# A change to a kernel

A Trainium2 kernel in Tile for eight cores. Each change is traced through the code before it is run; then its result is given, and at the end why.

## The inputs

From the reference program:

~~~python
D_MODEL = 1024
BATCH = 1
SEQ = 512
DEPTH = 2
GRID_W = 64
CTX_LEN = 256
N_MIXERS = 2
N_ATTN_LAYERS = (DEPTH + 1) // 2
N_SSM_LAYERS = DEPTH // 2
HEAD_DIM = 128
N_HEADS = D_MODEL // HEAD_DIM
N_KV_HEADS = 2
KV_REP = N_HEADS // N_KV_HEADS
Q_BLOCK = 128
ROPE_THETA = 10000.0
SSM_GROUP = 16
SSM_GROUPS = D_MODEL // SSM_GROUP
SSM_STATE = 64
STEP_MIN = 1e-3
STEP_MAX = 1e-1
D_FF = 2816
CONV_W = 3
N_MOD = 6
EPS = 1e-6
kernel_name = "hybrid_attn_s5_convffn_dit"
~~~

The reference program's inputs, by name, type and shape, before any split over the cores:

~~~text
x: bfloat16 [1, 512, 1024]
c: bfloat16 [1, 1024]
ctx: bfloat16 [1, 256, 1024]
c_ctx: bfloat16 [1024]
w_mod: bfloat16 [2, 1024, 6144]
b_mod: bfloat16 [2, 6144]
g_pre_mix: bfloat16 [2, 1024]
g_post_mix: bfloat16 [2, 1024]
g_pre_ffn: bfloat16 [2, 1024]
g_post_ffn: bfloat16 [2, 1024]
w_qkv: bfloat16 [1, 1024, 1536]
q_norm_g: bfloat16 [1, 128]
k_norm_g: bfloat16 [1, 128]
w_o: bfloat16 [1, 1024, 1024]
ssm_lambda_re: bfloat16 [1, 2, 64, 64]
ssm_lambda_im: bfloat16 [1, 2, 64, 64]
ssm_log_step: bfloat16 [1, 2, 64]
ssm_b_re: bfloat16 [1, 2, 64, 64, 16]
ssm_b_im: bfloat16 [1, 2, 64, 64, 16]
ssm_c_re: bfloat16 [1, 2, 64, 16, 64]
ssm_c_im: bfloat16 [1, 2, 64, 16, 64]
ssm_d: bfloat16 [1, 1024]
w_glu_a: bfloat16 [1, 1024, 1024]
w_glu_b: bfloat16 [1, 1024, 1024]
w_up: bfloat16 [2, 1024, 5632]
conv_w: bfloat16 [2, 3, 5632]
conv_b: bfloat16 [2, 5632]
w_down: bfloat16 [2, 2816, 1024]
~~~

## The kernel

This version passes the check below. Parts that the changes do not touch are left out, as marked.

~~~python
import math
import numpy as np
import concourse.bass as bass
from concourse import mybir
F32 = mybir.dt.float32
F16 = mybir.dt.float16
BF = mybir.dt.bfloat16
I32 = mybir.dt.int32
ACT = mybir.ActivationFunctionType
ALU = mybir.AluOpType
AX = mybir.AxisListType
GROUPS = [list(range(8))]
CORES = ("core_a", "core_b", "hbm")
EPS = 1e-6
KT = 8
NCTX, NLAT = 32, 64
FW = (128, 128, 96)
CTX, LAT = 0, 1
NS = (NCTX, NLAT)
def input_shard_spec():
    return {
        "c": (None, CORES),
# ... lines 23 to 34 left out
def _consts():
    f16 = np.float16
    ident = np.eye(128, dtype=f16)
    rot = np.zeros((128, 128), f16)
# ... lines 39 to 46 left out
    col = np.tile(np.arange(64, dtype=np.float32), 8)
# ... lines 48 to 54 left out
    c32 = np.concatenate([np.tile(pf[None], (64, 1)), np.tile(pb[None], (64, 1))]).astype(np.float32)
    return np.ascontiguousarray(c16), np.ascontiguousarray(c32)
class K:
    def __init__(self, tc, ins, out):
        self.tc, self.nc, self.ins, self.out = tc, tc.nc, ins, out
        self.uid = 0
        self.ut = {}
        self.pl, self.uid_mm = None, 0
        self.L = None
    def sync(self, inst, other):
        self.tc.add_manual_dep(
            inst.ins, other.ins.name,
            mybir.DependencyInfo(mybir.DependencyClass.Sync, mybir.DependencyReason.DATA), reason="gate")
    def table(self, name):
        self.nc.scalar.preload_act_table_set(name)
    def act(self, out, in_, func, **kw):
        return self.nc.scalar.activation(out, in_, func, **kw)
    def t(self, shape, dt, name, tag=None, pool=None, **kw):
        self.uid += 1
        pool = pool or self.sb
        return pool.tile(shape, dt, name=f"{name}_{self.uid}", tag=tag or f"{name}_{self.uid}", **kw)
    def rt(self, shape, dt, tag, pool=None):
        self.uid += 1
        return (pool or self.rot_pool).tile(shape, dt, name=f"{tag}_{self.uid}", tag=tag, bufs=2)
    def e2(self, shape, dt):
        self.uid += 1
        return self.E.tile(shape, dt, name=f"e2_{self.uid}", tag="e2", bufs=4)
    def ps(self):
        self.uid += 1
        if self.pl is not None and self.uid_mm % 7 >= 3:
            p = self.pl.tile([128, 512], F32, name=f"mx_{self.uid}", tag="mx", bufs=4)
        else:
            p = self.pp.tile([128, 512], F32, name=f"mm_{self.uid}", tag="mm", bufs=3)
        self.uid_mm += 1
        return p
    def ps2(self):
        self.uid += 1
        return self.pe.tile([128, 1024], F32, name=f"pair_{self.uid}", tag="pair", bufs=2)
    def psx(self):
        self.uid += 1
        return self.pp.tile([128, 512], F32, name=f"pre_{self.uid}", tag="pre", bufs=1)
    def psk(self):
        return self.ps()
    def coll(self, out, in_, kind, pat):
        with self.tc.collective(replica_groups=GROUPS, shared_outs=[out], sems=1) as cc:
            (r,) = cc.sems
            i = cc.remote_dma_broadcast_einops(out, in_, remote_sem=r, **{kind: pat})
            cc.wait_inc(r, i, acquire=[out])
    def block(self, outs):
        return self.tc.collective(replica_groups=GROUPS, shared_outs=outs, sems=len(outs))
    def send(self, cc, i, out, in_, kind):
        pat = {"repeat": "R p f -> S p R f", "rearrange": "R p S f -> S p R f"}[kind]
        n = cc.remote_dma_broadcast_einops(out, in_, remote_sem=cc.sems[i], **{kind: pat})
        cc.wait_inc(cc.sems[i], n, acquire=[out])
    def warm(self, n):
        p = self.psx()
        for _ in range(n):
            self.nc.tensor.matmul(p[:], lhsT=self.ones[:], rhs=self.wtile[:], start=True, stop=True)
    def allgather(self, out, in_):
        self.coll(out, in_, "repeat", "R p f -> S p R f")
    def alltoall(self, out, in_):
        self.coll(out, in_, "rearrange", "R p S f -> S p R f")
    def evac(self, i, out, in_):
        if i % 2 == 0:
            return self.nc.vector.tensor_copy(out, in_)
        return self.act(out, in_, ACT.Identity)
    def run(self):
        tc, nc = self.tc, self.nc
        E = mybir.EngineType
        with tc.sbuf_pool(name="sb", bufs=1) as self.sb, tc.sbuf_pool(name="rot", bufs=2) as self.rot_pool, \
                tc.psum_pool(name="pp", bufs=1) as self.pp, \
                tc.manual_schedule(engines={E.PE, E.DVE, E.Activation, E.SP, E.Pool}):
          with tc.sbuf_pool(name="early", bufs=1) as self.E, tc.psum_pool(name="pe", bufs=1) as self.pe:
            self.setup()
            self.entry()
            self.qkv()
            V, P = nc.vector, nc.gpsimd
            self.products(P, (2,))
            self.weights_sum(1)
            for b in range(2):
                for r in range(2):
                    self.turn_weights(b, r)
            next(self.bc)
            self.warm(3)
            self.wo(LAT)
            self.drain(self.bc)
            self.gather_h(CTX)
            bl = self.boundary(LAT, self.pwo[LAT], self.PM[0, 0], self.G[0, 1], self.S[0, 1], 0)
            next(bl)
            self.products(V, (3,), (0,))
            for g in range(4):
                self.kernel(g)
            self.drain(bl)
            self.gather_h(LAT)
            self.table("silu_and_others")
          with tc.sbuf_pool(name="late", bufs=1, reuse_waits="tile") as self.L, \
                  tc.psum_pool(name="pl", bufs=1, reuse_waits="tile") as self.pl:
            up = self.ffn_up(0, CTX)
            self.drain(up)
            self.mod_gemv(1, 0, 6, self.wm1)
            self.mod_send()
            self.products(V, (3,), (1,))
            self.weights_sum(2)
            for r in range(2):
                self.turn_weights(2, r)
            up = self.ffn_up(0, LAT)
            next(up)
            self.ffn_down(0, CTX)
            next(up)
            self.drain(up)
            self.table("natural_log_exp_and_others")
            self.products(V, (3,), (2, 3))
            self.weights_sum(3)
            self.scan_coefficients()
            self.ffn_down(0, LAT)
            for r in range(2):
                self.turn_weights(3, r)
            for g in range(4, 8):
                self.kernel(g)
            self.toeplitz()
            self.mod_finish()
            self.U = self.t([64, 8, 16, 16], F16, "U", tag="ds", bufs=2, pool=self.L)
            nc.vector.memset(self.U[:], 0.0)
            for s in (CTX, LAT):
                self.ffn_end(0, s)
            self.table("silu_and_others")
            self.ssm()
            self.table("natural_log_exp_and_others")
            self.glu_end()
            self.table("silu_and_others")
            self.warm(9)
            self.drain(self.ffn_up(1, LAT))
            self.warm(8)
            self.table("natural_log_exp_and_others")
            self.ffn_down(1, LAT)
            self.ffn_end(1, LAT)
    def drain(self, g):
        for _ in g:
            pass
    def load(self, out, in_, gate=None, eng=None):
        d = (eng or self.nc.sync).dma_start(out=out, in_=in_)
        if gate is not None:
            self.sync(d, gate)
        return d
    def setup(self):
        nc, ins, t = self.nc, self.ins, self.t
# ... lines 201 to 203 left out
        self.H = H = (slice(0, 64), slice(64, 128))
        aq, gq = nc.scalar, nc.gpsimd
        self.ones = t([128, 128], BF, "ones")
        nc.vector.memset(self.ones[:], 1.0)
        self.wtile = t([128, 512], BF, "wtile")
        nc.vector.memset(self.wtile[:], 0.0)
        self.eps = t([128, 3], F32, "eps")
        for i, v in enumerate((EPS, 16 * EPS, math.pi / 2)):
            nc.vector.memset(self.eps[:, i:i + 1], v)
        self.cvec = t([128, 2], BF, "cvec")
        self.load(self.cvec[:, 0:1], ins["c_ctx"].rearrange("(p f) -> p f", f=1), eng=aq)
        self.load(self.cvec[:, 1:2], ins["c"].rearrange("o (p f) -> p (o f)", f=1), eng=aq)
        wm0 = self.wm0 = t([128, 6144], BF, "wm0", tag="wm")
        self.load(wm0[:, 0:2048], ins["w_mod"][0][:, 0:2048])
        self.lst = t([128, 8], BF, "lst")
        self.lam = t([128, 2, 8], BF, "lam")
        self.c32 = t([128, n32.shape[1]], F32, "c32", pool=self.E)
        for d in range(2):
            for i, nm in enumerate(("ssm_lambda_im", "ssm_lambda_re")):
                self.load(self.lam[H[d], 1 - i, :], ins[nm][0][d].rearrange("g n -> n g"), eng=gq)
        for d in range(2):
            self.load(self.lst[H[d], :], ins["ssm_log_step"][0][d:d + 1, :].to_broadcast([64, 8]), eng=gq)
        self.c16 = t([128, 352], F16, "c16")
        self.load(self.c16[:], k16[:, 0:352])
        xo = t([96, 1024], BF, "xo", pool=self.E)
        self.xo = [xo[64:96, :], xo[0:64, :]]
        for s, nm in ((LAT, "x"), (CTX, "ctx")):
            self.load(self.xo[s], ins[nm][0][bass.ds(pid * NS[s], NS[s]), :])
        self.load(self.c32[:], k32[:])
        vr1 = t([96, 128], BF, "vr1", pool=self.E)
        self.load(vr1[:], ins["b_mod"].rearrange("l (m p) -> (l m) p", p=128))
        vr2 = t([67, 128], BF, "vr2", pool=self.E)
        for j, nm in enumerate(("g_pre_mix", "g_post_mix", "g_pre_ffn", "g_post_ffn")):
            self.load(vr2[16 * j:16 * j + 16, :], ins[nm].rearrange("l (k p) -> (l k) p", p=128))
        for j, nm in enumerate(("q_norm_g", "k_norm_g", "ssm_d")):
            self.load(vr2[64 + j:65 + j, :], ins[nm][:, :])
        self.ident, self.rotm, self.perm = (self.c16[:, a:b] for a, b in ((0, 128), (128, 256), (256, 352)))
        self.rope = t([128, 1024], F16, "rope", pool=self.E)
        self.cos, self.sin = self.rope[:, 0:512], self.rope[:, 512:1024]
        self.k16 = k16
        self.vr1, self.vr2 = vr1, vr2
    def columns_mm(self):
        nc = self.nc
        p = self.pcol = self.ps()
        nc.tensor.matmul(p[:, 0:96], lhsT=self.vr1[:], rhs=self.ident[0:96, 0:96], start=True, stop=True)
        nc.tensor.matmul(p[:, 128:195], lhsT=self.vr2[:], rhs=self.ident[0:67, 0:67], start=True, stop=True)
    def columns_copy(self):
        nc, t, p = self.nc, self.t, self.pcol
        self.bT = t([128, 2, 6, 8], F32, "bT")
        nc.vector.tensor_copy(self.bT[:].rearrange("p l m k -> p (l m k)"), p[:, 0:96])
        self.gT = t([128, 67], F32, "gT")
        nc.vector.tensor_copy(self.gT[:], p[:, 128:195])
        self.gq = t([128, 2], F32, "gq")
        nc.vector.tensor_scalar(self.gq[:, 0:1], self.gT[:, 64:65], 128 ** -0.5, None, ALU.mult)
        nc.vector.tensor_copy(self.gq[:, 1:2], self.gT[:, 65:66])
        self.gd = self.gT[:, 66:67]
    def g(self, kind, l):
        o = 16 * kind + 8 * l
        return self.gT[:, o:o + 8]
    def load_qk(self, gate):
        ins, t, pid = self.ins, self.t, self.pid
# ... lines 265 to 269 left out
        H = self.H
# ... lines 271 to 275 left out
        nc, ins, t, pid, H = self.nc, self.ins, self.t, self.pid, self.H
# ... lines 277 to 282 left out
        self.wu, self.wd = [], []
        self.load_ffn(0, gate)
        self.wm1 = self.t([128, 6144], BF, "wm1", tag="wm")
# ... lines 286 to 293 left out
        ins, t, pid = self.ins, self.t, self.pid
# ... lines 295 to 298 left out
        wd = t([128, 3, 1024], BF, "wd", tag="wd")
# ... lines 300 to 303 left out
    def conv_cols(self):
        nc = self.nc
        self.cv = self.t([128, 48], F32, "cv")
        p = self.psx()
        nc.tensor.matmul(p[:, 0:48], lhsT=self.vr3[:], rhs=self.ident[0:48, 0:48], start=True, stop=True)
        nc.vector.tensor_copy(self.cv[:], p[:, 0:48])
    def entry(self):
        nc, t, H = self.nc, self.t, self.H
        V = nc.vector
# ... lines 313 to 315 left out
        self.G, self.S, self.PM = {}, {}, {}
# ... lines 317 to 322 left out
        W = t([128, 3, 8], F32, "ssw", pool=self.E)
        self.warm(8)
        self.mod_gemv(0, 0, 2, self.wm0)
        g = self.mod_send()
        self.load_qk(g)
        self.act(dt[:], self.lst[:], ACT.Exp)
        V.tensor_mul(W[:, 0], self.lam[:, 0], dt[:])
        V.tensor_mul(W[:, 1], self.lam[:, 1], dt[:])
        self.reduce_angle(W[:, 1], W[:, 1], 8)
        self.reduce_angle(W[:, 2], W[:, 1], 8, 16.0)
        rbs, xr, px = [], [], []
        for s in range(2):
            n = NS[s]
            p = self.ps()
            o = (64, 0)[s]
            for k in range(KT):
                nc.tensor.matmul(p[:, k * n:(k + 1) * n], lhsT=self.xo[s][:, 128 * k:128 * k + 128], rhs=self.ident[o:o + n, o:o + n], start=True, stop=True)
            px.append(p)
        self.columns_mm()
        sqs = [self.rt([128, KT * n], BF, "bsq%d" % n) for n in NS]
        for s in range(2):
            self.act(sqs[s][:], px[s][:, 0:KT * NS[s]], ACT.Square)
        for s in range(2):
            rbs.append(self.stat(sqs[s], NS[s]))
        b = lambda i, w: W[:, i].unsqueeze(2).to_broadcast([128, 8, w])
        c = lambda a, w: self.c32[:, a:a + w].unsqueeze(1).to_broadcast([128, 8, w])
        mag = self.mag = t([128, 8, 34], F32, "mag")
        ang = self.ang = t([128, 2, 8, 82], F32, "ang")
        f0, f1 = (ang[:, i].rearrange("p b c -> p (b c)") for i in range(2))
        V.tensor_tensor(mag[:], b(0, 34), c(0, 34), ALU.mult)
        V.tensor_tensor(ang[:, 0, :, 0:34], b(1, 34), c(0, 34), ALU.mult)
        V.tensor_tensor(ang[:, 0, :, 34:82], b(2, 48), c(34, 48), ALU.mult)
        self.S_rot, self.C_rot = ang[:, 0, :, 34:82], ang[:, 1, :, 34:82]
        self.columns_copy()
        for s in range(2):
            n = NS[s]
            a = self.rt([128, KT * n], F16, "zm%d" % n)
            V.tensor_tensor(a[:].rearrange("p (k n) -> p k n", n=n), px[s][:, 0:KT * n].rearrange("p (k n) -> p k n", n=n), rbs[s][:].unsqueeze(1).to_broadcast([128, KT, n]), ALU.mult)
            xr.append(a)
        self.reduce_angle(f0, f0, 656)
        self.x = [t([128, KT * n], F32, "x0", tag="x%d" % s, bufs=2) for s, n in enumerate(NS)]
        self.act(mag[:], mag[:], ACT.Exp)
        self.table("silu_and_others")
        for s in range(2):
            self.act(self.x[s][:], px[s][:, 0:KT * NS[s]], ACT.Identity)
        self.mod_finish()
        G, S = self.G[0, 0], self.S[0, 0]
        self.ev = [t([128, 8, KT * n], F16, "ev", tag="ev%d" % s) for s, n in enumerate(NS)]
        with self.block([self.ev[0][:], self.ev[1][:]]) as cc:
            for s in range(2):
                n = NS[s]
                v3 = lambda a: a.rearrange("p (k n) -> p k n", n=n)
                bk = lambda a: a[:, s, :].unsqueeze(2).to_broadcast([128, KT, n])
                h = t([128, KT, n], F16, "h", tag="h%d" % s, bufs=2)
                V.tensor_tensor(v3(xr[s][:]), v3(xr[s][:]), bk(G), ALU.mult)
                V.tensor_tensor(h[:], v3(xr[s][:]), bk(S), ALU.add)
                self.send(cc, s, self.ev[s][:], h[:].rearrange("p k n -> p (k n)"), "repeat")
        inside = 1.0 - 4e-7
        self.act(f1, f0, ACT.Abs)
        self.act(f0, f0, ACT.Sin, scale=inside)
        self.act(f1, f1, ACT.Sin, scale=-inside, bias=self.eps[:, 2:3])
        self.output_matrix()
        self.table("natural_log_exp_and_others")
        self.warm(8)
        self.pole_powers()
    def mod_gemv(self, l, m0, m1, wm):
        nc = self.nc
        p = self.psx()
        pv = p[:, 0:(m1 - m0) * 16].rearrange("p (c s) -> p c s", s=2)
        for c in range((m1 - m0) * 8):
            o = (m0 * 8 + c) * 128
            nc.tensor.matmul(pv[:, c, :], lhsT=wm[:, o:o + 128], rhs=self.silu[:], start=True, stop=True)
        self.pend = (l, m0, m1, pv)
    def mod_send(self):
        nc, t = self.nc, self.t
        l, m0, m1, pv = self.pend
        nm = m1 - m0
        mine = t([128, 2, nm * 8], F32, "modp")
        cp = nc.vector.tensor_copy(mine[:], pv.rearrange("p c s -> p s c"))
        every = t([128, 8, 2 * nm * 8], F32, "mode", tag="mode")
        self.allgather(every[:], mine[:].rearrange("p s c -> p (s c)"))
        self.pend = (l, m0, m1, every)
        return cp
    def mod_finish(self):
        nc, t = self.nc, self.t
        l, m0, m1, every = self.pend
        nm = m1 - m0
        red = t([128, 2, nm, 8], F32, "modr")
        nc.vector.reduce_sum(red[:].rearrange("p s m k -> p (s m k)"), every[:].rearrange("p r f -> p f r"), axis=AX.X)
        for s in range(2):
            nc.vector.tensor_add(self.modT[:, l, s, m0:m1, :], red[:, s], self.bT[:, l, m0:m1, :])
        if m0 <= 1 < m1:
            self.pre_vec(l, 0)
        if m0 <= 4 < m1:
            self.pre_vec(l, 1)
        for i, m in ((0, 2), (1, 5)):
            if m0 <= m < m1:
                pm = self.PM[l, i] = t([128, 2, 8], F32, "PM")
                for s in range(2):
                    nc.vector.tensor_mul(pm[:, s], self.modT[:, l, s, m, :], self.g(1 + 2 * i, l))
    def pre_vec(self, l, i):
        nc = self.nc
        g = self.G[l, i] = self.t([128, 2, 8], F32, "G")
        for s in range(2):
            nc.vector.scalar_tensor_tensor(g[:, s], self.modT[:, l, s, 3 * i + 1, :], 1.0, self.g(2 * i, l), ALU.add, ALU.mult)
        self.S[l, i] = self.modT[:, l, :, 3 * i, :]
    def rsqrt(self, out, in_, scale, eps=0):
        P = in_.shape[0]
        w = in_.shape[1]
        ln = self.e2([P, w], F32) if w >= 256 else self.rt([P, w], F32, "ln%d" % w)
        self.act(ln[:], in_, ACT.Ln, scale=scale, bias=self.eps[0:P, eps:eps + 1])
        return self.act(out, ln[:], ACT.Exp, scale=-0.5)
    def qkv(self):
# ... lines 436 to 438 left out
        def proj(s, which, p):
            n = NS[s]
            ev = self.ev[s][:].rearrange("p r (k n) -> p r k n", n=n)
            for k in range(KT):
                i = nc.tensor.matmul(p[:, 0:8 * n].rearrange("p (r n) -> p r n", n=n), lhsT=self.wqkv[:, k, which, :], rhs=ev[:, :, k, :], start=(k == 0), stop=(k == KT - 1))
            return i
        vt = t([128, 768], BF, "vt", pool=self.E)
        def values(s):
            p = self.ps()
            proj(s, 2, p)
            o, w = (0, 256) if s == CTX else (256, 512)
            self.act(vt[:, o:o + w], p[:, 0:w], ACT.Identity)
        def turn_values(a, b):
            if True:
                p = self.ps()
                for j in range(a, b):
                    nc.tensor.matmul(p[:, 128 * (j - a):128 * (j - a) + 128], lhsT=vt[:, 128 * j:128 * j + 128], rhs=self.ident, start=True, stop=True)
                self.evac(1 if a else 0, self.v[:, a:b, :].rearrange("p a b -> p (a b)"), p[:, 0:128 * (b - a)])
        def square(p):
            sq = self.rt([128, 512], BF, "sq", self.E)
            self.act(sq[:], p, ACT.Square)
            return sq
        def stat(sq):
            p2 = self.ps()
            nc.tensor.matmul(p2[:], lhsT=self.ones[:], rhs=sq[:], start=True, stop=True)
            rb = self.e2([128, 512], F32)
            self.rsqrt(rb[:], p2[:], 1.0 / 128)
            return rb
        def norm(p, which, rb, N):
            qn = t([128, N], F16, "qn", pool=self.E)
            nc.vector.scalar_tensor_tensor(qn[:], p, self.gq[:, which:which + 1], rb, ALU.mult, ALU.mult)
            return qn
# ... lines 471 to 480 left out
        def diag(m):
            nc.vector.reciprocal(m[:, 2:3], m[:, 1:2])
            dg = self.rt([128, 128], F16, "dgp", self.E)
            nc.vector.tensor_scalar(dg[:], self.ident, m[:, 2:3], None, ALU.mult)
            return dg
        def soften(pr, m, p):
            self.act(pr, p, ACT.Exp, bias=m[:, 0:1], accum_out=m[:, 1:2])
        send = [t([128, 8, n], BF, "os", pool=self.E) for n in NS]
        self.orecv = [t([128, 8, n], BF, "or") for n in NS]
        pc = self.ps()
        self.bulk(proj(CTX, 1, pc[:, 0:256]))
        proj(CTX, 0, pc[:, 256:512])
        sc = square(pc[:, 0:512])
        values(CTX)
        rc = stat(sc)
        self.kT[CTX] = norm(pc[:, 0:256], 1, rc[:, 0:256], 256)
        self.qT[CTX] = norm(pc[:, 256:512], 0, rc[:, 256:512], 256)
        turn_values(0, 2)
        self.input_matrix()
        self.products(nc.gpsimd, (0,))
        pl = [self.ps2(), self.ps2()]
        proj(LAT, 1, pl[0][:, 0:512])
        sk = square(pl[0][:, 0:512])
        psc = self.psx()
        mc = [self.rt([128, 3], F32, "mx", self.E) for _ in range(2)]
        cs = [slice(256 * i, 256 * i + 256) for i in range(2)]
        prc = t([128, 512], F16, "prc", pool=self.E)
        for i in range(2):
            nc.tensor.matmul(psc[:, cs[i]], lhsT=self.qT[CTX][:, 128 * i:128 * i + 128], rhs=self.kT[CTX][:], start=True, stop=True)
        proj(LAT, 0, pl[1][:, 0:512])
        for i in range(2):
            nc.vector.tensor_reduce(mc[i][:, 0:1], psc[:, cs[i]], axis=AX.X, op=ALU.max, negate=True)
# ... lines 513 to 530 left out
        def scores(i):
            q = self.qT[LAT][:, 128 * i:128 * i + 128]
            p = sp[i] = self.ps2()
            nc.tensor.matmul(p[:, 256:512], lhsT=q, rhs=self.kT[CTX][:], start=True, stop=True)
            nc.tensor.matmul(p[:, 512:1024], lhsT=q, rhs=self.kT[LAT][:], start=True, stop=True)
        def peak(i):
            m = ms[i] = self.rt([128, 3], F32, "mx", self.E)
            nc.vector.tensor_reduce(m[:, 0:1], sp[i][:, 256:1024], axis=AX.X, op=ALU.max, negate=True)
        def turn(i, dg):
            pts[i] = [self.ps(), self.ps()]
            for j in range(6):
                nc.tensor.matmul(pts[i][j // 3][:, 128 * (j % 3):128 * (j % 3) + 128], lhsT=prs[i][:, 128 * j:128 * j + 128], rhs=dg[:], start=True, stop=True)
# ... lines 543 to 549 left out
        def copy_out(i, j):
            if i not in pTs:
                pTs[i] = self.rt([128, 6, 128], F16, "pT", self.E)
            self.evac(j, pTs[i][:, 3 * j:3 * j + 3, :].rearrange("p a b -> p (a b)"), pts[i][j][:, 0:384])
        def mix(i):
            p = po[i] = self.psx()
            for kt in range(6):
                nc.tensor.matmul(p[:, 0:128], lhsT=self.v[:, kt, :], rhs=pTs[i][:, kt, :], start=(kt == 0), stop=(kt == 5))
        def leave(i):
            self.act(send[LAT][:, 2 * i:2 * i + 2, :].rearrange("p a b -> p (a b)"), po[i][:, 0:128], ACT.Identity)
        pTs, po = {}, {}
        scores(0)
        scores(1)
        peak(0)
        mix_ctx()
        self.mod_gemv(0, 2, 6, self.wm0)
        cp = self.mod_send()
        self.load(self.wm1[:], self.ins["w_mod"][1], cp)
        self.products(nc.gpsimd, (1,))
        for i in range(6):
            if i < 4:
                pr = prs[i] = self.rt([128, 768], F16, "pr", self.E)
                soften(pr[:], ms[i], sp[i][:, 256:1024])
            if 1 <= i < 5:
                copy_out(i - 1, 1)
# ... lines 575 to 582 left out
            if i < 2:
                scores(i + 2)
            if i < 4:
                turn(i, dg)
            if 1 <= i < 5:
                mix(i - 1)
            if i == 3:
                self.weights_sum(0)
        self.alltoall(self.orecv[LAT][:], send[LAT][:])
        self.mod_finish()
        self.pwo = [None, None]
        self.wo(CTX)
        self.conv_cols()
        self.bc = self.boundary(CTX, self.pwo[CTX], self.PM[0, 0], self.G[0, 1], self.S[0, 1], 0)
    def wo(self, s):
        nc = self.nc
        n = NS[s]
        p = self.ps()
        for m in range(8):
            for k in range(KT):
                self.wo_last = nc.tensor.matmul(p[:, m * n:(m + 1) * n], lhsT=self.wo_w[:, k, 128 * m:128 * m + 128], rhs=self.orecv[s][:, k, :], start=(k == 0), stop=(k == KT - 1))
        self.pwo[s] = p[:, 0:8 * n]
    def stat(self, sq, n, eps=0):
        nc = self.nc
        p = self.ps()
        for k in range(KT):
            nc.tensor.matmul(p[:, 0:n], lhsT=self.ones[:], rhs=sq[:, k * n:(k + 1) * n], start=(k == 0), stop=(k == KT - 1))
        rb = self.rt([128, n], BF, "rstd%d" % n)
        self.rsqrt(rb[:], p[:, 0:n], 1.0 / 1024, eps)
        return rb
    def boundary(self, s, z, PM, G, S, eps):
        nc, t = self.nc, self.t
        n = NS[s]
        v3 = lambda a: a.rearrange("p (k n) -> p k n", n=n)
        bk = lambda a: a[:, s, :].unsqueeze(2).to_broadcast([128, KT, n])
        bt = lambda a: a.unsqueeze(1).to_broadcast([128, KT, n])
        sq = self.rt([128, KT * n], BF, "bsq%d" % n)
        self.act(sq[:], z, ACT.Square)
        zm = self.rt([128, KT * n], BF, "zm%d" % n)
        nc.vector.tensor_tensor(v3(zm[:]), v3(z), bk(PM), ALU.mult)
        rb = self.stat(sq, n, eps)
        nc.vector.tensor_tensor(v3(zm[:]), v3(zm[:]), bt(rb[:]), ALU.mult)
        xn = t([128, KT * n], F32, "xn", tag="x%d" % s, bufs=2)
        nc.vector.tensor_add(xn[:], self.x[s][:], zm[:])
        self.x[s] = xn
        sq2 = self.rt([128, KT * n], BF, "bsq%d" % n)
        self.act(sq2[:], xn[:], ACT.Square)
        yield 1
        xg = self.rt([128, KT * n], BF, "zm%d" % n)
        nc.vector.tensor_tensor(v3(xg[:]), v3(xn[:]), bk(G), ALU.mult)
        rb2 = self.stat(sq2, n)
        nc.vector.tensor_tensor(v3(xg[:]), v3(xg[:]), bt(rb2[:]), ALU.mult)
        self.h = t([128, KT, n], F16, "h", tag="h%d" % s, bufs=2)
        nc.vector.tensor_tensor(self.h[:], v3(xg[:]), bk(S), ALU.add)
    def gather_h(self, s):
        n = NS[s]
        ev = self.t([128, 8, KT * n], F16, "ev", tag="ev%d" % s)
        self.allgather(ev[:], self.h[:].rearrange("p k n -> p (k n)"))
        self.ev[s] = ev
    def ffn_up(self, l, s):
        nc, t = self.nc, self.t
        n = NS[s]
        N = 8 * n
        ev = self.ev[s][:].rearrange("p r (k n) -> p r k n", n=n)
        ut = self.ut[s] = t([128, 3, N], BF, "ut", tag="ut%d" % s)
        todo = []
        def gate(ft, ys):
            w = FW[ft]
            sl = self.rt([128, N], F32, "sl")
            self.act(sl[0:w], ys[0][0:w], ACT.Silu)
            nc.gpsimd.tensor_mul(ut[0:w, ft, :], sl[0:w], ys[1][0:w])
        for ft in range(3):
            w = FW[ft]
            ys = []
            for h in (1, 0):
                p = self.ps()
                for k in range(KT):
                    mm = nc.tensor.matmul(p[0:w, 0:N].rearrange("p (r n) -> p r n", n=n), lhsT=self.wu[l][:, k, h, 128 * ft:128 * ft + w], rhs=ev[:, :, k, :], start=(k == 0), stop=(k == KT - 1))
                    if l == 0 and s == LAT and ft == 0 and h == 1 and k == 0:
                        self.late_loads(mm)
                col = lambda tap: self.cv[0:w, 24 * h + 8 * ft + tap:24 * h + 8 * ft + tap + 1]
                y = self.rt([128, N], F32, "y%d" % h)
                self.act(y[0:w], p[0:w, 0:N], ACT.Identity, scale=col(3 * l + 1), bias=col(6 + l))
                nc.vector.scalar_tensor_tensor(y[0:w, 1:N], p[0:w, 0:N - 1], col(3 * l), y[0:w, 1:N], ALU.mult, ALU.add)
                nc.vector.scalar_tensor_tensor(y[0:w, 0:N - 1], p[0:w, 1:N], col(3 * l + 2), y[0:w, 0:N - 1], ALU.mult, ALU.add)
                ys.append(y)
            if ft:
                gate(ft - 1, prev)
            prev = ys
            if ft < 2:
                yield ft
        gate(2, prev)
    def late_loads(self, gate):
        ins, t = self.ins, self.t
        self.wg = []
        for nm in ("w_glu_b", "w_glu_a"):
            w = t([128, 8, 1024], BF, "wg", **(dict(tag="w16") if nm == "w_glu_a" else dict(pool=self.L)))
            src = ins[nm][0].rearrange("(k p) n -> p k n", p=128)
            for h in range(2):
                self.load(w[:, 4 * h:4 * h + 4], src[:, 4 * h:4 * h + 4], gate)
            self.wg.insert(0, w)
    def ffn_down(self, l, s):
        nc, t = self.nc, self.t
        n = NS[s]
        N = 8 * n
        rec = [t([128, 8, 4 * n], BF, "dr", tag="dr%d" % s, bufs=2, pool=self.L) for _ in range(2)]
        with self.block([rec[0][:], rec[1][:]]) as cc:
            for half in range(2):
                send = t([128, 8, 4, n], BF, "ds", tag="ds", bufs=2, pool=self.L)
                for mm in range(4):
                    m = 4 * half + mm
                    p = self.ps()
                    for ft in range(3):
                        w = FW[ft]
                        nc.tensor.matmul(p[:, 0:N], lhsT=self.wd[l][0:w, ft, 128 * m:128 * m + 128], rhs=self.ut[s][0:w, ft, :], start=(ft == 0), stop=(ft == 2))
                    self.evac(mm, send[:, :, mm, :], p[:, 0:N].rearrange("p (r n) -> p r n", n=n))
                self.send(cc, half, rec[half][:], send[:].rearrange("p r m n -> p r (m n)"), "rearrange")
        if l == 0 and s == CTX:
            self.rec = {}
        self.rec[s] = rec
    def ffn_end(self, l, s):
        nc, t = self.nc, self.t
        n = NS[s]
        p = self.ps()
        for half in range(2):
            for r in range(8):
                nc.tensor.matmul(p[:, half * 4 * n:(half + 1) * 4 * n], lhsT=self.ident, rhs=self.rec[s][half][:, r, :], start=(r == 0), stop=(r == 7))
        if l == 0:
            if s == CTX:
                self.u = []
            self.drain(self.boundary(s, p[:, 0:8 * n], self.PM[0, 1], self.G[1, 0], self.S[1, 0], 0))
            u = t([128, 8, n], F16, "u", pool=self.L)
            self.alltoall(u[:], self.h[:])
            self.u.append(u)
            return
        v3 = lambda a: a.rearrange("p (k n) -> p k n", n=n)
        z = p[:, 0:8 * n]
        sq = self.rt([128, KT * n], BF, "bsq%d" % n)
        self.act(sq[:], z, ACT.Square)
        zm = self.rt([128, KT * n], BF, "zm%d" % n)
        nc.vector.tensor_tensor(v3(zm[:]), v3(z), self.PM[1, 1][:, s, :].unsqueeze(2).to_broadcast([128, KT, n]), ALU.mult)
        rb = self.stat(sq, n)
        xb = self.rt([128, KT * n], BF, "bsq%d" % n)
        allx = [t([64, 8, 512], BF, "allx", tag=tg) for tg in ("w16", "wm")]
        out = self.out[0].rearrange("(r t) d -> t r d", r=8)
        with self.block([a[:] for a in allx]) as cc:
            for half in range(2):
                h = slice(256 * half, 256 * half + 256)
                nc.vector.tensor_tensor(v3(zm[:, h]), v3(zm[:, h]), rb[:].unsqueeze(1).to_broadcast([128, 4, n]), ALU.mult)
                nc.vector.tensor_add(xb[:, h], self.x[s][:, h], zm[:, h])
                p = self.ps()
                for k in range(4):
                    kk = 4 * half + k
                    nc.tensor.matmul(p[0:64, 128 * k:128 * k + 128], lhsT=xb[:, kk * n:(kk + 1) * n], rhs=self.ident, start=True, stop=True)
                fin = self.rt([64, 512], BF, "sl")
                self.evac(1, fin[:], p[0:64, :])
                self.send(cc, half, allx[half][:], fin[:], "repeat")
        for half in range(2):
            nc.sync.dma_start(out=out[:, :, 512 * half:512 * half + 512], in_=allx[half][:])
    def reduce_angle(self, out, in_, w, m=1.0):
        V = self.nc.vector
        k = self.t([128, w], F32, "pk", pool=self.E)[:]
        V.tensor_scalar(k, in_, m / (2 * math.pi), 12582912.0, ALU.mult, ALU.add)
        V.tensor_scalar(k, k, 12582912.0, 2 * math.pi, ALU.subtract, ALU.mult)
        V.scalar_tensor_tensor(out, in_, m, k, ALU.mult, ALU.subtract)
    def pole_powers(self):
        nc, t, H = self.nc, self.t, self.H
        V = nc.vector
        PW = self.PW = t([128, 2, 8, 34], F32, "PW")
        V.tensor_mul(PW[:, 0], self.mag[:], self.ang[:, 1, :, 0:34])
        V.tensor_mul(PW[:, 1], self.mag[:], self.ang[:, 0, :, 0:34])
        f = self.f = t([128, 8, 8], F32, "ff")
        a_re, a_im, den, nr, fr, fi, t1, t2 = (f[:, i] for i in range(8))
        for d in range(2):
            V.tensor_copy(f[H[d], 0:2], PW[H[d], :, :, (1, 16)[d]])
        lre, lim = self.lam[:, 0], self.lam[:, 1]
        V.tensor_mul(t1, lre, lre)
        V.tensor_mul(t2, lim, lim)
        V.tensor_scalar(nr, a_re, -1.0, None, ALU.add)
        V.tensor_add(den, t1, t2)
        V.tensor_mul(t1, nr, lre)
        V.reciprocal(den, den)
        V.tensor_mul(t2, a_im, lim)
        V.tensor_mul(fi, a_im, lre)
        V.tensor_add(fr, t1, t2)
        V.tensor_mul(t1, nr, lim)
        V.tensor_mul(fr, fr, den)
        V.tensor_sub(fi, fi, t1)
        V.tensor_mul(fi, fi, den)
    def input_matrix(self):
        t, raw, H = self.t, self.raw, self.H
        V = self.nc.vector
        bx = self.rt([128, 2, 2, 8, 16], F32, "y0")
        BX = self.BX = t([128, 2, 2, 8, 16], F16, "BX")
        for i in range(2):
            for r in range(2):
                V.tensor_tensor(bx[:, i, r], raw[:, r], self.f[:, 4 + i].unsqueeze(2).to_broadcast([128, 8, 16]), ALU.mult)
        V.tensor_sub(BX[:, 0, 0], bx[:, 0, 0], bx[:, 1, 1])
        V.tensor_add(BX[:, 0, 1], bx[:, 0, 1], bx[:, 1, 0])
        V.tensor_copy(BX[:, 1, 1], BX[:, 0, 0])
        V.tensor_scalar(BX[:, 1, 0], BX[:, 0, 1], -1.0, None, ALU.mult)
        BZ = self.BZ = t([128, 2, 2, 8, 16], F16, "BZ")
        V.memset(BZ[:], 0.0)
        for d in range(2):
            V.tensor_copy(BZ[H[d], d], BX[H[d], 0])
    def output_matrix(self):
        nc = self.nc
        CX = self.CX = self.t([128, 2, 2, 8, 16], F16, "CX")
        p = self.psx()
        for r in range(2):
            nc.tensor.matmul(p[:, 128 * r:128 * r + 128], lhsT=self.crow[:, r].rearrange("p a b -> p (a b)"), rhs=self.ident, start=True, stop=True)
        for (i, r), q, sg in (((0, 0), 0, 1.0), ((0, 1), 1, -1.0), ((1, 0), 1, -1.0), ((1, 1), 0, -1.0)):
            self.act(CX[:, i, r].rearrange("p a b -> p (a b)"), p[:, 128 * q:128 * q + 128], ACT.Identity, scale=sg)
        self.Kall = self.t([16, 8, 496], F16, "Kall")
        self.Wc = self.t([128, 2, 8, 18, 16], F16, "Wc")
        self.WT = self.t([128, 2, 8, 2, 128], F16, "WT")
        self.q = {}
    def products(self, eng, chunks, which=range(4)):
        for b in chunks:
            gs = slice(2 * b, 2 * b + 2)
            for w in which:
                X, r = (self.CX, self.BX)[w // 2], w % 2
                a, n = ((0, 18), (18, 16))[w // 2]
                self.q[b, w] = []
                for i in range(2):
                    q = self.t([128, 2, 18, 16], F16, "q", tag="q", bufs=16)
                    eng.tensor_tensor(q[:, :, 0:n], X[:, i, r][:, gs, :].unsqueeze(2).to_broadcast([128, 2, n, 16]), self.PW[:, i, gs, a:a + n].unsqueeze(3).to_broadcast([128, 2, n, 16]), ALU.mult)
                    self.q[b, w].append(q)
    def weights_sum(self, b):
        for r in range(2):
            q = self.q[b, r]
            self.nc.vector.tensor_tensor(self.Wc[:, r, 2 * b:2 * b + 2], q[0][:], q[1][:], ALU.add)
    def turn_weights(self, b, r):
        p = self.psk()
        q = self.q[b, 2 + r]
        for g in range(2):
            for h in range(2):
                for i in range(2):
                    self.nc.tensor.matmul(p[:, 128 * (2 * g + h):128 * (2 * g + h) + 128], lhsT=q[i][:, g, 8 * h:8 * h + 8, :].rearrange("p a b -> p (a b)"), rhs=self.ident, start=(i == 0), stop=(i == 1))
        self.act(self.WT[:, r, 2 * b:2 * b + 2].rearrange("p a b c -> p (a b c)"), p[:], ACT.Identity)
    def kernel(self, g):
        p = self.psk()
        for lo, hi, terms in ((0, 240, ((1, 32),)), (240, 256, ((1, 272), (0, 0))), (256, 496, ((0, 16),))):
            mm = [(d, o, r) for d, o in terms for r in range(2)]
            for i, (d, o, r) in enumerate(mm):
                self.nc.tensor.matmul(p[0:16, lo:hi], lhsT=self.BZ[:, d, r, g, :], rhs=self.Wc[:, r, g].rearrange("p a b -> p (a b)")[:, o:o + hi - lo], start=(i == 0), stop=(i == len(mm) - 1))
        self.act(self.Kall[:, g, :], p[0:16, 0:496], ACT.Identity)
    def scan_coefficients(self):
        V, H = self.nc.vector, self.H
        D0 = self.D0 = self.t([128, 2, 2, 4, 48], F32, "D0")
        for d, i in ((0, 16), (1, 1)):
            for r in range(2):
                for b in range(2):
                    V.tensor_copy(D0[H[d], b, r], self.mag[H[d], 4 * b:4 * b + 4, i:i + 1].to_broadcast([64, 4, 48]))
        V.memset(D0[:].rearrange("p a b c d -> p (a b c) d")[:, :, 0:1], 0.0)
    def toeplitz(self):
        M = self.M = self.t([128, 8, 512], F16, "ev", tag="ev1")[:].rearrange("p a (b c) -> p (a b c)", b=2).rearrange("p (h g c) -> p h g c", h=2, g=8)
        for j in range(16):
            self.load(M[(j % 8) * 16:(j % 8) * 16 + 16, j // 8], self.Kall[:, :, (15 - j) * 16:(15 - j) * 16 + 256])
    def ssm(self):
        nc, t, H = self.nc, self.t, self.H
        V = nc.vector
        uc, ul = (u[:].rearrange("p a b -> p (a b)") for u in self.u)
        U = self.U
        e = 0
        for u, q in ((uc, slice(0, 16)), (ul, slice(32, 64))):
            u3 = u.rearrange("p (q j) -> p q j", j=16)
            for jb in range(4):
                p = self.ps()
                for jj in range(4):
                    last = nc.tensor.matmul(p[q, 128 * jj:128 * jj + 128], lhsT=u3[:, :, 4 * jb + jj], rhs=self.ident, start=True, stop=True)
                self.evac(e, U[q, :, 4 * jb:4 * jb + 4, :].rearrange("p g j c -> p j g c"), p[q].rearrange("p (j g c) -> p j g c", g=8, c=16))
                e += 1
        self.load_ffn(1, last)
        ub = t([128, 8, 2, 96], F16, "ub", tag="dr1", bufs=2, pool=self.L)
        for gb in range(4):
            p = self.ps()
            for gg in range(2):
                for h in range(2):
# ... lines 862 to 864 left out
        Y = t([32, 16, 8, 16], BF, "Y", tag="ds", bufs=2, pool=self.L)
# ... lines 866 to 901 left out
        def states(b, ha, hb):
            gs = slice(4 * b, 4 * b + 4)
            for r, op in ((0, ALU.subtract), (1, ALU.add)):
                for d in range(2):
                    o = St[H[d], r, gs, :] if d == 0 else St[H[d], r, gs, ::-1]
                    V.tensor_tensor(o, ha[H[d], r], hb[H[d], 1 - r], op)
# ... lines 908 to 922 left out
        py = self.ps()
# ... lines 924 to 951 left out
    def glu_end(self):
        self.drain(self.boundary(LAT, self.z2[:], self.PM[1, 0], self.G[1, 1], self.S[1, 1], 1))
        self.gather_h(LAT)
def kernel(tc, ins, outs):
    K(tc, ins, outs[0]).run()
~~~

## The check

Each version is built for the chip and then run in the instruction-level simulator with its race detector on. The run must end, and the outputs must be finite and agree with the reference within bounds. A version can fail by a data race, a semaphore race, a deadlock, NaN or inf, wrong values, a read of memory that it has not written, or a refusal by the build. The simulator fills memory that was never written with NaN and refuses most reads of bytes that still belong to an earlier tile. Tile gives a tile its slot at its first write; tiles of one tag take their slots in the order in which the code first writes them, while other ready work may be reordered; a deadlock over slots is found when the kernel is built.

## Change 1, to the kernel above

~~~diff
--- before.py
+++ after.py
@@ -129,65 +129,79 @@
             self.entry()
             self.qkv()
             V, P = nc.vector, nc.gpsimd
+            next(self.bc)
             self.products(P, (2,))
-            self.weights_sum(1)
-            for b in range(2):
-                for r in range(2):
-                    self.turn_weights(b, r)
+            self.weights_sum(0)
+            self.turn_weights(0, 0)
             next(self.bc)
-            self.warm(3)
+            self.turn_weights(0, 1)
+            self.warm(2)
             self.wo(LAT)
             self.drain(self.bc)
             self.gather_h(CTX)
+            self.weights_sum(1)
             bl = self.boundary(LAT, self.pwo[LAT], self.PM[0, 0], self.G[0, 1], self.S[0, 1], 0)
             next(bl)
-            self.products(V, (3,), (0,))
-            for g in range(4):
-                self.kernel(g)
+            self.turn_weights(1, 0)
+            next(bl)
+            self.mod_gemv(1, 0, 6, self.wm1)
             self.drain(bl)
             self.gather_h(LAT)
+            self.mod_send()
+            self.products(P, (3,))
             self.table("silu_and_others")
           with tc.sbuf_pool(name="late", bufs=1, reuse_waits="tile") as self.L, \
                   tc.psum_pool(name="pl", bufs=1, reuse_waits="tile") as self.pl:
-            up = self.ffn_up(0, CTX)
+            self.drain(self.ffn_up(0, CTX))
+            up = self.ffn_up(0, LAT)
+            next(up)
+            self.drain(self.ffn_down(0, CTX))
+            next(up)
+            self.mod_finish()
             self.drain(up)
-            self.mod_gemv(1, 0, 6, self.wm1)
-            self.mod_send()
-            self.products(V, (3,), (1,))
+            self.table("natural_log_exp_and_others")
+            down = self.ffn_down(0, LAT)
+            next(down)
             self.weights_sum(2)
+            self.weights_sum(3)
+            ec = self.ffn_end(0, CTX)
+            next(ec)
+            next(down)
+            next(ec)
+            self.drain(down)
+            self.turn_weights(1, 1)
+            self.kernel(0)
+            self.kernel(1)
+            next(ec)
+            self.drain(ec)
             for r in range(2):
                 self.turn_weights(2, r)
-            up = self.ffn_up(0, LAT)
-            next(up)
-            self.ffn_down(0, CTX)
-            next(up)
-            self.drain(up)
-            self.table("natural_log_exp_and_others")
-            self.products(V, (3,), (2, 3))
-            self.weights_sum(3)
-            self.scan_coefficients()
-            self.ffn_down(0, LAT)
+            for g in range(2, 4):
+                self.kernel(g)
+            el = self.ffn_end(0, LAT)
+            next(el)
+            for g in range(4, 6):
+                self.kernel(g)
+            next(el)
+            next(el)
+            for g in range(6, 8):
+                self.kernel(g)
+            self.toeplitz()
+            self.drain(el)
             for r in range(2):
                 self.turn_weights(3, r)
-            for g in range(4, 8):
-                self.kernel(g)
-            self.toeplitz()
-            self.mod_finish()
-            self.U = self.t([64, 8, 16, 16], F16, "U", tag="ds", bufs=2, pool=self.L)
-            nc.vector.memset(self.U[:], 0.0)
-            for s in (CTX, LAT):
-                self.ffn_end(0, s)
+            self.scan_coefficients()
             self.table("silu_and_others")
             self.ssm()
             self.table("natural_log_exp_and_others")
             self.glu_end()
             self.table("silu_and_others")
-            self.warm(9)
+            self.warm(10)
             self.drain(self.ffn_up(1, LAT))
-            self.warm(8)
             self.table("natural_log_exp_and_others")
-            self.ffn_down(1, LAT)
-            self.ffn_end(1, LAT)
+            self.drain(self.ffn_down(1, LAT))
+            self.warm(5)
+            self.drain(self.ffn_end(1, LAT))
     def drain(self, g):
         for _ in g:
             pass
@@ -222,7 +236,7 @@
             for i, nm in enumerate(("ssm_lambda_im", "ssm_lambda_re")):
                 self.load(self.lam[H[d], 1 - i, :], ins[nm][0][d].rearrange("g n -> n g"), eng=gq)
         for d in range(2):
-            self.load(self.lst[H[d], :], ins["ssm_log_step"][0][d:d + 1, :].to_broadcast([64, 8]), eng=gq)
+            self.load(self.lst[H[d], :], ins["ssm_log_step"][0][d:d + 1, :].to_broadcast([64, 8]), eng=aq)
         self.c16 = t([128, 352], F16, "c16")
         self.load(self.c16[:], k16[:, 0:352])
         xo = t([96, 1024], BF, "xo", pool=self.E)
@@ -244,7 +258,7 @@
         self.vr1, self.vr2 = vr1, vr2
     def columns_mm(self):
         nc = self.nc
-        p = self.pcol = self.ps()
+        p = self.pcol = self.psx()
         nc.tensor.matmul(p[:, 0:96], lhsT=self.vr1[:], rhs=self.ident[0:96, 0:96], start=True, stop=True)
         nc.tensor.matmul(p[:, 128:195], lhsT=self.vr2[:], rhs=self.ident[0:67, 0:67], start=True, stop=True)
     def columns_copy(self):
@@ -338,12 +352,13 @@
             for k in range(KT):
                 nc.tensor.matmul(p[:, k * n:(k + 1) * n], lhsT=self.xo[s][:, 128 * k:128 * k + 128], rhs=self.ident[o:o + n, o:o + n], start=True, stop=True)
             px.append(p)
-        self.columns_mm()
         sqs = [self.rt([128, KT * n], BF, "bsq%d" % n) for n in NS]
         for s in range(2):
             self.act(sqs[s][:], px[s][:, 0:KT * NS[s]], ACT.Square)
         for s in range(2):
             rbs.append(self.stat(sqs[s], NS[s]))
+        self.columns_mm()
+        self.warm(18)
         b = lambda i, w: W[:, i].unsqueeze(2).to_broadcast([128, 8, w])
         c = lambda a, w: self.c32[:, a:a + w].unsqueeze(1).to_broadcast([128, 8, w])
         mag = self.mag = t([128, 8, 34], F32, "mag")
@@ -353,13 +368,17 @@
         V.tensor_tensor(ang[:, 0, :, 0:34], b(1, 34), c(0, 34), ALU.mult)
         V.tensor_tensor(ang[:, 0, :, 34:82], b(2, 48), c(34, 48), ALU.mult)
         self.S_rot, self.C_rot = ang[:, 0, :, 34:82], ang[:, 1, :, 34:82]
-        self.columns_copy()
+        k = self.t([128, 656], F32, "pk", pool=self.E)[:]
         for s in range(2):
             n = NS[s]
             a = self.rt([128, KT * n], F16, "zm%d" % n)
             V.tensor_tensor(a[:].rearrange("p (k n) -> p k n", n=n), px[s][:, 0:KT * n].rearrange("p (k n) -> p k n", n=n), rbs[s][:].unsqueeze(1).to_broadcast([128, KT, n]), ALU.mult)
             xr.append(a)
-        self.reduce_angle(f0, f0, 656)
+            if s == 0:
+                V.tensor_scalar(k, f0, 1.0 / (2 * math.pi), 12582912.0, ALU.mult, ALU.add)
+        V.tensor_scalar(k, k, 12582912.0, 2 * math.pi, ALU.subtract, ALU.mult)
+        V.tensor_sub(f0, f0, k)
+        self.columns_copy()
         self.x = [t([128, KT * n], F32, "x0", tag="x%d" % s, bufs=2) for s, n in enumerate(NS)]
         self.act(mag[:], mag[:], ACT.Exp)
         self.table("silu_and_others")
@@ -383,7 +402,6 @@
         self.act(f1, f1, ACT.Sin, scale=-inside, bias=self.eps[:, 2:3])
         self.output_matrix()
         self.table("natural_log_exp_and_others")
-        self.warm(8)
         self.pole_powers()
     def mod_gemv(self, l, m0, m1, wm):
         nc = self.nc
@@ -497,7 +515,7 @@
         self.qT[CTX] = norm(pc[:, 256:512], 0, rc[:, 256:512], 256)
         turn_values(0, 2)
         self.input_matrix()
-        self.products(nc.gpsimd, (0,))
+        self.products(nc.gpsimd, (0, 1))
         pl = [self.ps2(), self.ps2()]
         proj(LAT, 1, pl[0][:, 0:512])
         sk = square(pl[0][:, 0:512])
@@ -565,7 +583,6 @@
         self.mod_gemv(0, 2, 6, self.wm0)
         cp = self.mod_send()
         self.load(self.wm1[:], self.ins["w_mod"][1], cp)
-        self.products(nc.gpsimd, (1,))
         for i in range(6):
             if i < 4:
                 pr = prs[i] = self.rt([128, 768], F16, "pr", self.E)
@@ -586,8 +603,6 @@
                 turn(i, dg)
             if 1 <= i < 5:
                 mix(i - 1)
-            if i == 3:
-                self.weights_sum(0)
         self.alltoall(self.orecv[LAT][:], send[LAT][:])
         self.mod_finish()
         self.pwo = [None, None]
@@ -621,6 +636,7 @@
         zm = self.rt([128, KT * n], BF, "zm%d" % n)
         nc.vector.tensor_tensor(v3(zm[:]), v3(z), bk(PM), ALU.mult)
         rb = self.stat(sq, n, eps)
+        yield 1
         nc.vector.tensor_tensor(v3(zm[:]), v3(zm[:]), bt(rb[:]), ALU.mult)
         xn = t([128, KT * n], F32, "xn", tag="x%d" % s, bufs=2)
         nc.vector.tensor_add(xn[:], self.x[s][:], zm[:])
@@ -648,9 +664,10 @@
         todo = []
         def gate(ft, ys):
             w = FW[ft]
+            eng = nc.gpsimd if s == LAT and ft == 0 else nc.vector
             sl = self.rt([128, N], F32, "sl")
             self.act(sl[0:w], ys[0][0:w], ACT.Silu)
-            nc.gpsimd.tensor_mul(ut[0:w, ft, :], sl[0:w], ys[1][0:w])
+            eng.tensor_mul(ut[0:w, ft, :], sl[0:w], ys[1][0:w])
         for ft in range(3):
             w = FW[ft]
             ys = []
@@ -686,20 +703,32 @@
         n = NS[s]
         N = 8 * n
         rec = [t([128, 8, 4 * n], BF, "dr", tag="dr%d" % s, bufs=2, pool=self.L) for _ in range(2)]
-        with self.block([rec[0][:], rec[1][:]]) as cc:
-            for half in range(2):
-                send = t([128, 8, 4, n], BF, "ds", tag="ds", bufs=2, pool=self.L)
-                for mm in range(4):
-                    m = 4 * half + mm
-                    p = self.ps()
-                    for ft in range(3):
-                        w = FW[ft]
-                        nc.tensor.matmul(p[:, 0:N], lhsT=self.wd[l][0:w, ft, 128 * m:128 * m + 128], rhs=self.ut[s][0:w, ft, :], start=(ft == 0), stop=(ft == 2))
-                    self.evac(mm, send[:, :, mm, :], p[:, 0:N].rearrange("p (r n) -> p r n", n=n))
-                self.send(cc, half, rec[half][:], send[:].rearrange("p r m n -> p r (m n)"), "rearrange")
-        if l == 0 and s == CTX:
+        snd = [t([128, 8, 4, n], BF, "ds", tag="ds", bufs=2, pool=self.L) for _ in range(2)]
+        p = {}
+        def mm(m, fts):
+            if m not in p:
+                p[m] = self.ps()
+            for ft in fts:
+                w = FW[ft]
+                nc.tensor.matmul(p[m][:, 0:N], lhsT=self.wd[l][0:w, ft, 128 * m:128 * m + 128], rhs=self.ut[s][0:w, ft, :], start=(ft == 0), stop=(ft == 2))
+            if 2 in fts:
+                self.evac(1 if s == CTX else m + 1, snd[m // 4][:, :, m % 4, :], p[m][:, 0:N].rearrange("p (r n) -> p r n", n=n))
+        if s == CTX:
             self.rec = {}
         self.rec[s] = rec
+        with self.block([rec[0][:], rec[1][:]]) as cc:
+            for m in range(6):
+                mm(m, (0, 1))
+            for m in range(4):
+                mm(m, (2,))
+            self.send(cc, 0, rec[0][:], snd[0][:].rearrange("p r m n -> p r (m n)"), "rearrange")
+            yield 0
+            for m in (4, 5):
+                mm(m, (2,))
+            yield 1
+            for m in (6, 7):
+                mm(m, (0, 1, 2))
+            self.send(cc, 1, rec[1][:], snd[1][:].rearrange("p r m n -> p r (m n)"), "rearrange")
     def ffn_end(self, l, s):
         nc, t = self.nc, self.t
         n = NS[s]
@@ -710,7 +739,8 @@
         if l == 0:
             if s == CTX:
                 self.u = []
-            self.drain(self.boundary(s, p[:, 0:8 * n], self.PM[0, 1], self.G[1, 0], self.S[1, 0], 0))
+            yield 0
+            yield from self.boundary(s, p[:, 0:8 * n], self.PM[0, 1], self.G[1, 0], self.S[1, 0], 0)
             u = t([128, 8, n], F16, "u", pool=self.L)
             self.alltoall(u[:], self.h[:])
             self.u.append(u)
@@ -788,7 +818,7 @@
     def output_matrix(self):
         nc = self.nc
         CX = self.CX = self.t([128, 2, 2, 8, 16], F16, "CX")
-        p = self.psx()
+        p = self.ps2()
         for r in range(2):
             nc.tensor.matmul(p[:, 128 * r:128 * r + 128], lhsT=self.crow[:, r].rearrange("p a b -> p (a b)"), rhs=self.ident, start=True, stop=True)
         for (i, r), q, sg in (((0, 0), 0, 1.0), ((0, 1), 1, -1.0), ((1, 0), 1, -1.0), ((1, 1), 0, -1.0)):
@@ -826,7 +856,7 @@
             mm = [(d, o, r) for d, o in terms for r in range(2)]
             for i, (d, o, r) in enumerate(mm):
                 self.nc.tensor.matmul(p[0:16, lo:hi], lhsT=self.BZ[:, d, r, g, :], rhs=self.Wc[:, r, g].rearrange("p a b -> p (a b)")[:, o:o + hi - lo], start=(i == 0), stop=(i == len(mm) - 1))
-        self.act(self.Kall[:, g, :], p[0:16, 0:496], ACT.Identity)
+        self.evac(g, self.Kall[:, g, :], p[0:16, 0:496])
     def scan_coefficients(self):
         V, H = self.nc.vector, self.H
         D0 = self.D0 = self.t([128, 2, 2, 4, 48], F32, "D0")
@@ -843,7 +873,8 @@
         nc, t, H = self.nc, self.t, self.H
         V = nc.vector
         uc, ul = (u[:].rearrange("p a b -> p (a b)") for u in self.u)
-        U = self.U
+        U = t([64, 8, 16, 16], F16, "U", tag="ds", bufs=2, pool=self.L)
+        V.memset(U[:].rearrange("p a b c -> p (a b c)"), 0.0)
         e = 0
         for u, q in ((uc, slice(0, 16)), (ul, slice(32, 64))):
             u3 = u.rearrange("p (q j) -> p q j", j=16)
~~~

### Trace

1. Hunks in the diff's order.
- run(): `next(self.bc)` comes first. Chunk 0 is summed and turned there, chunk 1 later. `products(P, (3,))` replaces the three V calls. `turn_weights(1, 1)` moves behind `ffn_down(0, LAT)`. ffn_down and ffn_end become generators, mod_gemv/mod_send for layer 1 move earlier, U moves into ssm, warm counts change.
- setup: `lst` loads move from gq to aq.
- columns_mm: tag mm to tag pre (one slot). entry: columns_mm moves after stat, `warm(18)` is added, reduce_angle is inlined, columns_copy is later, `warm(8)` is removed.
- qkv: `products(nc.gpsimd, (0, 1))` replaces (0,) and a later (1,). `weights_sum(0)` at i == 3 is removed.
- boundary: one more `yield 1`. ffn_up: gate runs on V except for LAT ft 0, which stays on Pool.
- ffn_down: six PSUM tiles open at once, both `ds` tiles made up front, two yields. ffn_end: `yield 0`, then `yield from`.
- output_matrix: psx to ps2. kernel: evac alternates engines. ssm: U is made and zeroed there.

2. setup. aq is nc.scalar; that queue may issue a plain DMA, and the broadcast source stays on the DRAM side. Closed.

3. columns_mm and warm(18). Does PE block on tag pre (one slot)? The earlier pre tile from `mod_gemv` is read by the copy in mod_send, earlier on DVE. columns_mm writes pre, then warm wants the slot and waits for columns_copy on DVE. DVE before columns_copy needs px and rbs, whose matmuls (`self.stat`) stand before columns_mm on PE. No cycle. mod_finish reads bT after columns_copy in code order, and gT likewise. Closed by `self.columns_copy()` standing before `self.mod_finish()`.

4. Inlined angle. Old form: k = round(f0/2π)·2π, out = f0·1 − k. New form: the same k in two steps, then `V.tensor_sub(f0, f0, k)`. The name `k` is assigned after the `for k in range(KT)` loop and is not used as an index later in that function's printed lines. Same values.

5. output_matrix in ps2: tag pair, two slots, pool pe is open in entry. ACT reads PSUM and writes SBUF, which is legal. Later users are the two ps2 tiles in qkv; CX is read by products. No conflict.

6. Generators. boundary yields twice. bc: next, next, drain. bl: next, next, drain. ffn_end(0): yields 0, 1, 1; ec gets three next calls and a drain; el the same. ffn_down: LAT gets next, next, drain, and CTX a drain. ffn_end(1) contains yield, so it is a generator, and it is drained. No StopIteration escapes. `self.rec[s] = rec` is set before the block, and `next(ec)` reads rec[CTX], whose block was closed by the earlier drain.

7. Layer 1 modulation. mod_gemv writes pre and mod_send reads pv after `self.drain(bl)`; no psx call lies between. mod_finish runs before ec uses `self.G[1, 0]`. Closed.

8. PSUM in ffn_down. ps() cycles three mm and four mx tiles. Tiles m = 0..5 are six live tiles out of seven. The previous holders are ffn_up tiles, read by ACT and DVE ops that stand earlier on those queues. m 0..3 are evacuated before the first yield, freeing four. ec then takes one for p, one for stat; m 6 and 7 take two more. Allocation order runs through freed tiles. No cycle seen here.

9. Tag q, bufs=16. Are the slots enough at each trip? Each chunk is 4 w × 2 i = 8 tiles.
- Chunks 0 and 1 in qkv: 16 tiles, full.
- `products(P, (2,))`: needs chunk 0's 8. Pool waits for `weights_sum(0)` on DVE (w 0, 1) and `turn_weights(0, 0)`, `(0, 1)` on PE (w 2, 3). What lies ahead of these on PE and DVE is boundary(CTX) work, which needs wo(CTX) and collectives issued before. Pool's products(2) is not needed by them. It proceeds.
- Afterwards chunk 1 has 8 live and chunk 2 has 8 live. `weights_sum(1)` frees four; `turn_weights(1, 0)`, reading `self.q[1, 2]`, frees two. q[1, 3], two tiles, is read only by `turn_weights(1, 1)`.
- `products(P, (3,))`: free slots are 16 − 8 (chunk 2) − 2 (q[1, 3]) = 6. Trips w = 0, 1, 2 take six. Trip w = 3 needs two more.

10. Who frees the seventh and eighth slots? Candidates: q[1, 3] by `turn_weights(1, 1)` on PE, coded after `self.drain(down)`; chunk 2 w 0, 1 by `weights_sum(2)` on DVE, coded after `next(down)`, where down is `ffn_down(0, LAT)`; chunk 2 w 2, 3 by turn_weights(2, r), later still. So Pool stops at w = 3 until one of these.

11. Does anything ahead of those need Pool after products(3)? `eng = nc.gpsimd if s == LAT and ft == 0 else nc.vector`: gate(0) of `ffn_up(0, LAT)` puts `eng.tensor_mul(ut[0:w, ft, :], sl[0:w], ys[1][0:w])` on Pool. In code it follows products(3). `tc.manual_schedule(engines={E.PE, E.DVE, E.Activation, E.SP, E.Pool})` names Pool, so the queue follows code order as far as the name tells. The mul therefore sits behind the blocked w = 3 tensor_tensor.
 Next: `ffn_down(0, LAT)`, mm(0, (0, 1)), has `rhs=self.ut[s][0:w, ft, :]` with ft = 0, so PE waits for that mul. PE then reaches neither `turn_weights(1, 1)` nor the matmuls that finish m = 1 and m = 3. On DVE the evacs use `m + 1`, even for m = 1 and 3, so `V.tensor_copy` of m = 1 waits for PE, and `weights_sum(2)` stands behind it.
 Cycle: Pool w = 3 waits for a q slot; the slot waits for weights_sum(2) or turn_weights(1, 1); these wait on DVE or PE for ffn_down(0, LAT); that waits for ut[LAT] ft 0 from Pool behind w = 3.

12. Was it avoided before? There chunk 1 was fully turned before any chunk 3 product, so eight slots were free; chunk 3 also ran on V in pieces, and no Pool op stood behind a blocked product. Here the two slots of q[1, 3] are held. Could the scheduler pass the gate's mul ahead of w = 3? Only if manual scheduling let Pool deviate from code order; the printed list speaks against that.

13. Remaining: U's memset in ssm precedes the evacs that fill parts of it; tag ds has two slots, whose prior tiles are snd of LAT, already sent. kernel's evac by DVE from PSUM into SBUF fp16 is legal. toeplitz follows all eight kernel calls. scan_coefficients runs before ssm. Nothing else fails.

14. Weighing. The shortage of two slots in tag q closes a ring through Pool, PE and DVE in every code-ordered schedule. It would be met when the build assigns slots, before any data are computed. The one doubt is whether Pool work may be reordered. The forecast is a slot deadlock.

Verdict before the run: it deadlocks (chance of passing: 10 in 100).

### Result

The version deadlocked.

~~~text
concourse.bass_interp.DeadlockException: Deadlock detected!
Tile y0_272_1363 (needed by I-1364, InstActivation from kernel.py::71) is waiting for a slot of tag 'y0' of pool 'rot' (bufs=2); all of that tag's slots are held by y0_246_1242, y0_262_1318.
Tile q_222_1112 (needed by I-1113, InstTensorTensor from kernel.py::839) is waiting for a slot of tag 'q' of pool 'sb' (bufs=16); all of that tag's slots are held by q_100_488, q_179_853, q_180_855, q_181_857, q_182_859, q_183_861, q_184_863, q_185_865, q_186_867, q_216_1100, q_217_1102, q_218_1104, q_219_1106, q_220_1108, q_221_1110, q_99_486.
If the tiles on a line above must be live at the same time, raise bufs= for their tag or give some of them another tag.
Core 0, ins I-1115, InstTensorTensor from kernel.py::839 deadlocked waiting for instruction I-1113, InstTensorTensor from kernel.py::839 to start in instruction I-1115
Core 0, ins I-1250, InstRemoteDMABroadcastHostgenTriggerAnt from kernel.py::719 deadlocked waiting for instruction I-1115, InstTensorTensor from kernel.py::839 to start in instruction I-1250
Core 0, ins I-1251, InstRegisterAlu from kernel.py::719 deadlocked waiting for instruction I-1250, InstRemoteDMABroadcastHostgenTriggerAnt from kernel.py::719 to start in instruction I-1251
Core 0, ins I-1278, InstRemoteDMABroadcastHostgenTriggerAnt from kernel.py::107 deadlocked waiting for instruction I-1250, InstRemoteDMABroadcastHostgenTriggerAnt from kernel.py::719 to complete in instruction I-1278
Core 0, ins I-1278, InstRemoteDMABroadcastHostgenTriggerAnt from kernel.py::107 deadlocked waiting for instruction I-1251, InstRegisterAlu from kernel.py::719 to start in instruction I-1278
Core 0, ins I-1279, InstRemoteWaitInc from kernel.py::108 deadlocked waiting for instruction I-1278, InstRemoteDMABroadcastHostgenTriggerAnt from kernel.py::107 to complete in instruction I-1279
[cut]
~~~

## Trying a fix

Steps 9 to 11 found this shortage: q_222 waits while q_99 and q_100 are chunk 1's w = 3 pair; the message adds that I-1250, the collective at line 719, queues behind I-1115. The repair must free that pair before products(P, (3,)); turning it early needs no extra SBUF.

~~~diff
--- before.py
+++ after.py
@@ -144,4 +144,5 @@
             next(bl)
             self.turn_weights(1, 0)
+            self.turn_weights(1, 1)
             next(bl)
             self.mod_gemv(1, 0, 6, self.wm1)
@@ -170,5 +171,4 @@
             next(ec)
             self.drain(down)
-            self.turn_weights(1, 1)
             self.kernel(0)
             self.kernel(1)
~~~

All eight slots of chunk 1 are now released by work coded before products(P, (3,)), and chunks 2 and 3 fill exactly 16. Pool can reach the collective and the gate. The early turn takes one more of the three mm slots and shifts the mm/mx phase until the old position; its earlier tiles have short-lived readers, so no ring is expected. A slot shortage or race later in the reordered tail could still show. Chance of passing: 83 in 100.

The patched version passed the check.

The run confirms that freeing the `q[1, 3]` pair earlier ends the deadlock; the patched version was not run on a chip. The patch cures the fault and gives up the late place of `turn_weights(1, 1)`, which now stands ahead of the rest of `boundary(LAT)` on PE. "The repair must free that pair" is too strong: `weights_sum(2)` placed ahead of `self.products(P, (3,))` would release four slots, and a higher `bufs` would add them.

## Why change 1 failed

The rule comes from the message and the code: a tile waits until a slot of its tag is released, and instructions of an engine under `tc.manual_schedule` start in code order. A release that the waiting tile needs must therefore not depend on work queued behind the waiting producer.

The earlier kernel summed and turned all of chunk 1 before any chunk 3 product, so those eight slots were released by work that needed nothing queued later on Pool.

On a chip. The build stops while the instructions are being ordered, so no program exists and nothing reaches a chip.

The trace in hindsight. Steps 9 to 11 decided it. Step 11 takes the ring through `ffn_down(0, LAT)`. Those waits exist, but the message also shows ACT held at y0_272 in `ffn_up`: gate 0's multiply on Pool is the last reader of y0_246, so ACT stops before `ffn_down(0, LAT)`. The trace did not look at tag `y0` or at the collective work queued on Pool.

Step 12 is false in "no Pool op stood behind a blocked product": in the earlier kernel `products(P, (2,))` needs eight slots while only the four from `weights_sum(0)` were released ahead of it in code, and the CTX gather's broadcast came later. It was safe because the remaining releases needed no later Pool op.

Two lists in the trace are incomplete, without effect on the result. Step 5 counts two later `ps2` tiles in `qkv`, but `scores(i)` takes four more. Step 8 calls all previous holders `ffn_up` tiles, but ahead of `ffn_down(0, LAT)` the last seven `ps()` tiles include m = 5, 6 and 7 of `ffn_down(0, CTX)`, which ACT evacuates earlier.

The doubt in steps 12 and 14 about Pool reordering is settled by the "to start" waits. The patched version passed with the same `bufs`, so the two held slots were what closed the ring.

To carry over. When producers of a shared tag are moved earlier or merged, count the tiles still unread at that point against `bufs`, and check that enough slots are freed by readers that do not depend on work queued behind the blocked producer on the producer's engine.
